# A change to a kernel

A Trainium2 kernel in Tile. Each change is traced through the code before it is run; then its result is given, and at the end why.

## The inputs

From the reference program:

~~~python
D_MODEL = 2048
BATCH = 1
SEQ = 256
DEPTH = 1
N_META = 16
N_HEADS = 8
N_KV_HEADS = 2
HEAD_DIM = 128
ATTN_WIDTH = N_HEADS * HEAD_DIM
KV_WIDTH = N_KV_HEADS * HEAD_DIM
N_IDX_HEADS = 16
IDX_DIM = 64
TOPK_MAX = 256
CONV_WIDTH = D_MODEL // 2
CONV_K = 3
D_FF = 5632
ROPE_THETA = 500000.0
ROT_DIV = 4
Q_BLOCK = 128
EPS = 1e-6
kernel_name = "hybrid_dsa_shortconv_macaron_block"
SPLITS = [ATTN_WIDTH, KV_WIDTH, KV_WIDTH, N_IDX_HEADS * IDX_DIM, IDX_DIM, N_IDX_HEADS,
          CONV_WIDTH, CONV_WIDTH, CONV_WIDTH, D_MODEL, D_MODEL]
IN_COLS = int(sum(SPLITS))
SPLIT_POINTS = [int(v) for v in np.cumsum(SPLITS)[:-1]]
_drawn_inputs = setup_inputs
def setup_inputs(seed: int = 0) -> dict:
    key = jax.random.key(seed)
    ks = jax.random.split(key, 20)
    f32 = jnp.float32
    def w(k, shape, fan_in):
        return jax.random.normal(k, shape, f32) * (fan_in ** -0.5)
    def gain(k, shape):
        return 1.0 + 0.02 * jax.random.normal(k, shape, f32)
    L = DEPTH
    return {
        "x": jax.random.normal(ks[0], (BATCH, SEQ, D_MODEL), f32),
        "meta_tokens": jax.random.normal(ks[1], (N_META, D_MODEL), f32),
        "ffn1_norm_g": gain(ks[2], (L, D_MODEL)),
        "ffn1_w_gate": w(ks[3], (L, D_MODEL, D_FF), D_MODEL),
        "ffn1_w_up": w(ks[4], (L, D_MODEL, D_FF), D_MODEL),
        "ffn1_w_down": w(ks[5], (L, D_FF, D_MODEL), D_FF),
        "mix_norm_g": gain(ks[6], (L, D_MODEL)),
        "w_in": w(ks[7], (L, D_MODEL, IN_COLS), D_MODEL),
        "q_norm_g": gain(ks[8], (L, HEAD_DIM)),
        "k_norm_g": gain(ks[9], (L, HEAD_DIM)),
        "conv_w": w(ks[10], (L, CONV_K, CONV_WIDTH), CONV_K),
        "conv_b": 0.01 * jax.random.normal(ks[11], (L, CONV_WIDTH), f32),
        "w_attn_branch": w(ks[12], (L, ATTN_WIDTH, D_MODEL), ATTN_WIDTH),
        "w_conv_branch": w(ks[13], (L, CONV_WIDTH, D_MODEL), CONV_WIDTH),
        "w_out": w(ks[14], (L, D_MODEL, D_MODEL), D_MODEL),
        "ffn2_norm_g": gain(ks[15], (L, D_MODEL)),
        "ffn2_w_gate": w(ks[16], (L, D_MODEL, D_FF), D_MODEL),
        "ffn2_w_up": w(ks[17], (L, D_MODEL, D_FF), D_MODEL),
        "ffn2_w_down": w(ks[18], (L, D_FF, D_MODEL), D_FF),
    }
def setup_inputs(seed=0):
    import zlib
    import numpy as np
    out = dict(_drawn_inputs(seed))
    spreads = {}
    factors = {'ffn1_norm_g': 4.243,
     'q_norm_g': 84.061,
     'k_norm_g': 27.85,
     'conv_b': 48.138,
     'ffn2_norm_g': 7.819}
    for name, (base, spread) in spreads.items():
        noise = np.random.default_rng([zlib.crc32(name.encode()), seed]).standard_normal(out[name].shape)
        drawn = base * np.exp(spread * noise) if base else spread * noise
        out[name] = __import__('jax').numpy.asarray(drawn.astype(out[name].dtype))
    for name, factor in factors.items():
        out[name] = (out[name] * factor).astype(out[name].dtype)
    return out
~~~

## The kernel

This version passes the check below. Parts that the changes do not touch are left out, as marked.

~~~python
from contextlib import ExitStack
import numpy as np
import concourse.bass as bass
import concourse.tile as tile
from concourse import mybir
from concourse._compat import with_exitstack
F32 = mybir.dt.float32
F32R = mybir.dt.float32r
AF = mybir.ActivationFunctionType
ALU = mybir.AluOpType
AX = mybir.AxisListType
P = 128
D = 2048
KD = D // P
# ... lines 15 to 18 left out
SEQ = 256
META = 16
T = META + SEQ
H = 8
# ... lines 23 to 26 left out
CW = 1024
KC = CW // P
# ... lines 29 to 42 left out
SMALL = 3 * KD + 3 * KC + KC + 2 * HD
# ... lines 44 to 49 left out
WARM = 4, 4, 1
LINE = 64
PITCH = 5 * LINE
LATER = LINE - META
SUB = 1024
# ... lines 55 to 60 stand in the diff
JOBS = 46
LATE_FROM = 4
LATE_EVERY = 6
DOWN_MIXED = {6: (6, 8, 9, 10), 5: (5, 6, 7)}
LAST = 0, 5, 6, 1, 7, 2, 3, 4, 8, 9
RAW = 2048
LAG = dict(
# ... lines 68 to 74 stand in the diff
    return [(i, x) for i in chunks for x in ("ABCD" if i in mixed else "01")]
def down_chunks(g, d):
    return LAST if g and d else range(2 * GROUPS[g])
# ... lines 78 to 83 stand in the diff
        self.loads, self.subs = [], []
        self.raw, self.ready = {}, {}
        self.n_loaded = self.n_split = self.at = 0
        self.blocks, self.waiting, self.steps = [], [], []
        self.first = []
        self.kept, self.done = 0, set()
        self.more, self.turn, self.ahead = [], 0, AHEAD
        self.more_raw, self.n_raw = [], 0
    def add(self, src, n, width, cuts=()):
        per = min(SUB // width, SUB // P)
        g = len(self.loads)
        self.loads.append((src, n * width, cuts))
# ... lines 96 to 116 stand in the diff
                between.pop(0)()
        self.raw[self.n_loaded] = raw
        self.n_loaded += 1
    def load(self, upto, between=(), queues=()):
        between, queues = list(between), list(queues)
        while self.n_loaded < upto:
            self.load_one(between, queues)
    def fill(self):
        while self.n_loaded < min(len(self.loads), self.kept + RAW_BUFS + len(self.more_raw)):
            self.load_one()
# ... lines 127 to 134 stand in the diff
            nc.scalar.activation(hi[:, :n], raw, AF.Copy)
            nc.vector.tensor_sub(lo[:, :n], raw, hi[:, :n].bitcast(F32))
            self.ready[self.n_split] = [
                (hi[:, i * width : (i + 1) * width], lo[:, i * width : (i + 1) * width]) for i in range(kk)
            ]
            self.n_split += 1
            self.done.update(done)
            while self.kept in self.done:
                self.kept += 1
            self.fill()
    def place(self):
        if self.more:
            self.turn = (self.turn + 1) % (SPLIT_BUFS + len(self.more))
            if self.turn < len(self.more):
                return self.more[self.turn]
        return [self.split_pool.tile([P, SUB], F32R, name=n) for n in ("whi", "wlo")]
    def put(self, fn, slot):
        (self.waiting if slot % 2 else self.first).append((self.at + slot // 2, fn))
    def later(self, fn, lag=1, least=0):
        self.waiting.append((max(self.at + lag - 1, least), fn))
    def early(self, fn, lag=1, least=0):
        self.first.append((max(self.at + lag - 1, least), fn))
# ... lines 157 to 161 left out
    def next(self):
        if not self.blocks:
# ... lines 164 to 166 left out
            self.split(self.at + 1 + self.ahead)
# ... lines 168 to 180 left out
def tile_decoder_layer(
# ... lines 182 to 199 left out
    wgu2: bass.AP,
    wd2: bass.AP,
    out: bass.AP,
):
    nc = tc.nc
    const = ctx.enter_context(tc.tile_pool(name="const", bufs=1))
    raw_pool = ctx.enter_context(tc.tile_pool(name="rawp", bufs=RAW_BUFS))
    split_pool = ctx.enter_context(tc.tile_pool(name="splitp", bufs=SPLIT_BUFS))
    tmp = ctx.enter_context(tc.tile_pool(name="tmp", bufs=2))
    psum = ctx.enter_context(tc.tile_pool(name="psum", bufs=MM_BUFS, space=bass.MemoryType.PSUM))
    ctx.enter_context(tc.manual_schedule())
    st = Stream(nc, raw_pool, split_pool)
    def chunks(src, i0, i1, width=P):
        for i in range(i0, i1):
            st.add(src[i], RAW // width, width)
    st.add(wgu1[0], RAW // P, P, (4, 8, 12))
    st.add(wgu1[1], RAW // P, P, (4, 8))
# ... lines 217 to 224 left out
    chunks(wcv, 0, 3 * KC)
    chunks(wgc, 0, KD * 3 // 2, 512)
    chunks(wga, 0, KD * 3 // 2, 512)
    chunks(wo, 0, KD, 512)
    gu = down = 0
    made = []
# ... lines 231 to 241 stand in the diff
            sums = {i: scratch.tile([P, RAW], F32, name=f"sums{down + i}") for i in now}
            made += [(wd2[down + i], x) for i, x in sums.items()]
            for i, name in order(down_chunks(g, d), now):
                st.add_part(name, wd2[down + i], sums.get(i))
# ... lines 246 to 254 left out
    dense = flat[:, : KD * 2 * SEQ].rearrange("p (k i t) -> p k i t", k=KD, i=2)
    beyond = flat[:, KD * 2 * SEQ :].rearrange("p (i c) -> p i c", i=2)
# ... lines 257 to 259 left out
    sums = const.tile([P, 4, 2], F32, name="sums")
# ... lines 261 to 266 left out
    tmp.tile([P, 48], F32, name="fill", bufs=1)
# ... lines 268 to 285 left out
    st.later(tables, 16)
    o = 3 * KD
    gains = [first[:, :KD]] + [small[:, i * KD : (i + 1) * KD] for i in (1, 2)]
    cw = small[:, o : o + 3 * KC].rearrange("p (c k) -> p c k", k=3)
    cb = small[:, o + 3 * KC : o + 4 * KC]
    gq = small[:, o + 4 * KC : o + 4 * KC + HD]
    gk = small[:, o + 4 * KC + HD : o + 4 * KC + 2 * HD]
    def mm_tile(name="mm"):
        return psum.tile([P, 512], F32, name=name, tag="mm")
    def aux_tile(name="aux"):
        return psum.tile([P, 2, 512], F32, name=name, tag="aux", bufs=2)
# ... lines 297 to 303 left out
        nc.tensor.matmul(ps, whi, xhi, start=first, stop=False)
        nc.tensor.matmul(ps, whi, xlo, start=False, stop=False)
# ... lines 306 to 332 left out
    def quads(c, m, x, mixed, chunks, after_mixed, tail=False):
# ... lines 334 to 337 left out
        for i, name in order(chunks, mixed):
# ... lines 339 to 345 left out
            else:
                s1, s2, s3, s4 = (lambda part, q=q, i=i: mixed[i](q, part) for q in range(4))
# ... lines 348 to 353 left out
        at = 0
# ... lines 355 to 377 left out
    def split_into(hi, lo, src):
        nc.scalar.activation(hi, src, AF.Copy)
        nc.vector.tensor_sub(lo, src, hi.bitcast(F32))
    def parts(at):
        return (lambda k, c0=0, c1=T: act[:, k, 0, at + c0 : at + c1]), (
            lambda k, c0=0, c1=T: act[:, k, 1, at + c0 : at + c1]
        )
    def next_act(d, gain, c0, at, by_vector=False):
# ... lines 386 to 393 left out
    def square(d, c0):
        x = h[:, d, c0:]
        to = ssq[d % 2][:, c0:]
        sq = to if d < 2 else tmp.tile([P, T], F32, name="sq")[:, c0:]
        nc.scalar.activation(sq, x, AF.Square)
        if d > 1:
            nc.vector.tensor_add(to, to, sq)
    def rsqrt(dst, src, shape, scale, view=lambda x: x):
        n, m = shape
        v, y, z = (view(tmp.tile([P, T], F32, name=f"rs_{i}", bufs=1)[:n, :m]) for i in "vyz")
        def root():
            nc.vector.tensor_scalar(v, src, scale, EPS, op0=ALU.mult, op1=ALU.add)
            nc.scalar.activation(z, v, AF.Sqrt)
        def inverse():
# ... lines 408 to 411 left out
            nc.vector.tensor_mul(dst, y, z)
        return root, inverse
    def turned(dst, src, rows, cols):
        nc.vector.transpose(dst[rows * 32 : rows * 32 + 32], src[cols * 32 : cols * 32 + 32])
    def norm(row, lag, cols=False):
        box = {}
# ... lines 418 to 434 left out
        st.later(total, lag)
        st.early(across, lag + 1)
        st.later(lambda: box[0][0](), lag + 1)
        st.later(inverse, lag + 2)
    def start_tiles(two, n, xhi, xlo):
        four = [two[i // 2][:, i % 2, :] for i in range(4)]
        for k in range(KD):
            for ps in four:
# ... lines 443 to 465 stand in the diff
        with tc.tile_pool(name="ffn1", bufs=2, reuse_waits="tile") as fp:
            mid = fp.tile([P, FHALF, 2, PITCH], F32R, name="mid", bufs=1)
            i_hi, i_lo = (mid[:, :, i, PITCH - n :] for i in range(2))
            def gate(pg, box):
                box["t"] = fp.tile([P, n], F32, name="t")
                nc.vector.tensor_mul(box["t"], pg[:, :n], R)
            def silu(box):
                box["s"] = fp.tile([P, n], F32, name="s")
                nc.scalar.activation(box["s"], box["t"], AF.Silu)
            def times(pu, box):
                box["v"] = fp.tile([P, n], F32, name="v")
# ... lines 477 to 483 stand in the diff
            for c in range(2):
                for f in range(FHALF):
                    box = {}
                    side = int(c == 0 and f < 2)
                    if side:
                        if f == 0:
                            four = start_tiles(two, n, xhi, xlo)
                        pg, pu = four[2 * f : 2 * f + 2]
# ... lines 492 to 494 left out
                    st.later(lambda pg=pg, box=box: gate(pg, box), 1, least)
                    st.later(lambda box=box: silu(box), 2, least + 1)
                    if not side:
                        fmajor(pu[:, :n], xhi, xlo, KD)
                    st.later(lambda pu=pu, box=box: times(pu, box), 1 + side, least + 1)
                    st.later(lambda f=f, box=box: split_into(i_hi[:, f, :], i_lo[:, f, :], box["v"]), 2 + side, least + 1)
                for d in range(KD):
                    pd = mm_tile("pd")
                    fmajor(pd[:, :n], lambda k: i_hi[:, k, :], lambda k: i_lo[:, k, :], FHALF)
                    st.later(lambda d=d, pd=pd: add_to(h[:, d], pd, 0.5, False))
                    if c == 1:
                        st.later(lambda d=d: (next_act(d, gains[1], 0, LATER), square(d, 0)), 2)
# ... lines 507 to 518 left out
    def move_blocks(x):
        hold = scratch.tile([P, 4, 2, P], F32, name="hold", bufs=2)
        nc.gpsimd.dma_start(hold, x)
        of_quarter = hold.rearrange("(r f) q j c -> q f r (j c)", r=4)
        for q in range(4):
            nc.gpsimd.dma_start(x[q * 32 : q * 32 + 32], of_quarter[q])
    def turned_block(x, f):
        return x[:, :, :, f * 32 : f * 32 + 32].rearrange("p r j b -> p j r b")
    def ffn_tokens():
        with ExitStack() as pools:
            fp = pools.enter_context(tc.tile_pool(name="ffn2", bufs=1, reuse_waits="tile"))
            mid = fp.tile([P, 4 * GROUPS[0], 2, SEQ], F32R, name="mid")
            u = fp.tile([P, 4, 512], F32, name="u")
            order_of = [*FIRST_MIXED, *(i for i in MIXED if i not in FIRST_MIXED)]
            comb = fp.tile([P, 3, 3, 2, P], F32R, name="comb")
            kept = {i: [comb[:, n, q] for q in range(3)] for n, i in enumerate(order_of[:3])}
            written = set()
            def known(key, x):
                assert key in written, key
                return x
            mixed = {
                i: lambda q, part, i=i: known(i, kept[i][q - 1][:, part] if q else halves[:, 2 * i, part, 1])
                for i in MIXED
# ... lines 542 to 544 left out
            st.ahead = AHEAD + len(st.more)
            st.more_raw = [fp.tile([P, RAW], F32, name="raws") for _ in range(MORE_RAW)]
            below = fp.tile([P, min(len(DOWN_MIXED[6]), 3), 3, 2, P], F32R, name="below")
            halves = dense.rearrange("p k i (j t) -> p k i j t", j=2)
# ... lines 549 to 556 left out
            def put(fns, slots):
                for fn, slot in zip(fns, slots, strict=True):
                    st.put(fn, slot)
            def combos(x, i, parts, key):
                y = pool_of_sums()[:, :HALF].rearrange("p (b j t) -> p b j t", b=2, j=2)
                z = pool_of_sums()[:, HALF : 2 * HALF].rearrange("p (q t) -> p q t", q=4)
                x = x[:, 2 * i : 2 * i + 2].bitcast(F32)
                sub, add = nc.vector.tensor_sub, nc.vector.tensor_add
                out = [
                    lambda: add(y, x[:, :, 0], x[:, :, 1]),
                    lambda: add(z[:, 0], y[:, 0, 1], y[:, 1, 1]),
                    lambda: sub(z[:, 1], z[:, 0], y[:, 0, 0]),
                    lambda: sub(z[:, 2], y[:, 0, 0], y[:, 0, 1]),
                    lambda: sub(z[:, 3], y[:, 1, 0], z[:, 1]),
                ]
                q = 0
                for part in parts:
                    n = part.shape[1]
                    out += halves_of(part[:, :, 0], part[:, :, 1], z[:, q : q + n])
                    q += n
                out[-1] = lambda last=out[-1]: (last(), written.add(key))
                return out
            def act_combos(i):
                if i in order_of[:3]:
                    rest = [comb[:, order_of.index(i)]]
                else:
                    kept[i] = [
                        tmp.tile([P, T], F32R, name=f"rs_{n}", bufs=1)[:, : 2 * P].rearrange("p (i t) -> p i t", i=2)
# ... lines 585 to 587 left out
                return combos(halves, i, [halves[:, 2 * i : 2 * i + 1, :, 1], *rest], i)
            spare = []
            extra = fp.tile([P, T], F32R, name="extra")
            def homes(g, n):
                if g or n < 3:
                    return [halves[:, 3 * n : 3 * n + 3, :, 0] if g else below[:, n]]
# ... lines 594 to 597 left out
            def down_combos(g, n, i):
                return combos(middle, i, [middle[:, 2 * i : 2 * i + 1, :, 1], *homes(g, n)], (g, i))
            def down_sum(g, n, i):
                def of(q, part):
                    if not q:
                        return known((g, i), middle[:, 2 * i, part, 1])
                    x = homes(g, n)
                    return known((g, i), x[q - 1][:, 0, part] if len(x) == 3 else x[0][:, q - 1, part])
                return of
            late["x"] = lambda: fp.tile([P, 4, 2, P], F32, name="mt")
            late["done"] = lambda g: written.add(("act", g))
            written.update(("act", g) for g in late["early"])
            root, inverse = rsqrt(rcol[:, 0, :2], sums[:, 0], (P, 2), 1.0 / D)
            def add_up():
                for g in (0, 2):
                    nc.vector.tensor_add(sums[:, g], sums[:, g], sums[:, g + 1])
                nc.vector.tensor_add(sums[:, 0], sums[:, 0], sums[:, 2])
            put((add_up, root, lambda: (inverse(), nc.scalar.activation(rcol[:, 1, :2], rcol[:, 0, :2], AF.Copy, scale=0.5), written.add("rcol"))), LAG["factors"])
            ends = u[:, 0::3]
            def spread(m):
                add = nc.vector.tensor_add
                return (
                    lambda: nc.scalar.activation(u[:, 1], m[1], AF.Copy),
                    lambda: add(u[:, 0], m[6], u[:, 1]),
                    lambda: add(u[:, 2], m[7], u[:, 0]),
                    lambda: add(ends, m[5][:, None, :].to_broadcast([P, 2, 512]), u[:, 0::2]),
                )
# ... lines 625 to 634 left out
            def silu():
                s = gate_of()
                return [
                    lambda j=j: nc.scalar.activation(s[:, j - 1], s[:, j - 1], AF.Silu, scale=known("rcol", rcol[:, 0, j - 1 : j]))
# ... lines 639 to 642 left out
                return [lambda: nc.vector.tensor_mul(s, ends, s)]
            def turn_gated(box):
                s = gate_of()
                def one(j):
                    if j == 0:
# ... lines 648 to 657 stand in the diff
                        lambda x=x, hi=hi, lo=lo: nc.vector.tensor_sub(lo, x(), hi.bitcast(F32)),
                    ]
                return out[::2], out[1::2]
            def split_last(to, m, f, g):
                split_into(to[:, :, 0], to[:, :, 1], m)
                written.update({("mid", g, f, 0), ("mid", g, f, 1)})
            turns = [0]
            def banks():
                sides = []
                for _ in range(2):
                    one, two = mm_tile("one"), mm_tile("two")
                    sides.append((aux_tile("three"), one, two))
# ... lines 670 to 674 left out
            def out_columns(d, j):
                queue = nc.gpsimd if st.n_loaded < len(st.loads) else (nc.sync, nc.scalar)[j - 1]
                queue.dma_start(out[j - 1, :, d * 512 : (d + 1) * 512], ht[d][:, j - 1])
            def half_to(to, x, j):
                scale = known("rcol", rcol[:, 1, j - 1 : j])
                nc.vector.scalar_tensor_tensor(to, x, scale, to, op0=ALU.mult, op1=ALU.add)
            def halves_to(to, x):
                for j in (1, 2):
                    half_to(to[:, j - 1], x[:, j - 1], j)
            def gather_down(d, x, c, last):
                if not last:
                    return [lambda: halves_to(ht[d], x)] + [
                        lambda j=j: half_to(ht[d + 1][:, j - 1], c[j, 1], j) for j in (1, 2)
                    ]
                def one(j, q):
# ... lines 690 to 695 stand in the diff
                    (st.waiting if at % 2 else st.first).append((base + at // 2, fn))
            for g, n in enumerate(GROUPS):
                for f in range(n):
                    box = {}
                    x, c, m = banks()
                    if f == g == 0:
                        for i, *slots in zip(order_of, LAG["act_combos"], LAG["act_split"]):
                            if i in order_of[3:]:
                                st.put(lambda i=i, slots=slots, base=st.at: put_last(i, slots, base), LAG["factors"][-1] + 1)
# ... lines 705 to 713 stand in the diff
                    to = mid[:, 4 * f : 4 * f + 4]
# ... lines 715 to 722 stand in the diff
                    else:
                        put(times(), LAG["last_times"])
                        def turn(r, box=box):
                            if r == 0:
                                box["m"] = fp.tile([P, 4, SEQ], F32, name="mt")
                            turn_columns(box["m"], gate_of(), r)
                        put([lambda r=r: turn(r) for r in range(4)], LAG["last_turn"])
                        st.put(lambda to=to, box=box, f=f, g=g: split_last(to, box["m"], f, g), LAG["last_split"])
                def middle_tokens(k, j, part, g=g):
                    return known(("mid", g, k // 4, j - 1), mid[:, k, part, (j - 1) * P : j * P])
                for q, (i, *slots) in enumerate(zip(DOWN_MIXED[n], LAG["below"], LAG["below_split"])):
                    fns = down_combos(g, q, i)
                    first = fns[0]
                    fns[0] = lambda first=first, i=i, g=g: ([known(("mid", g, i // 2, j), 0) for j in range(2)], first())
                    put(fns, 5 * (slots[0],) + (len(fns) - 5) * (slots[1],))
                for d in (0, 2):
                    x, c, m = banks()
                    every = (*DOWN_MIXED[n], *LAST_MORE)
                    now = {i: down_sum(g, every.index(i), i) for i in down_mixed(g, d)}
                    if g and d:
                        for i, *slots in zip(LAST_MORE, LAG["late_below"], LAG["late_split"]):
                            put(down_combos(g, every.index(i), i), 5 * (slots[0],) + 4 * (slots[1],))
                    def after(m=m, d=d):
                        put(spread(m), LAG["spread"])
                        put([lambda q=q: halves_to(ht[d + q], ends if q else u[:, 1:3]) for q in range(2)], LAG["half"])
                    quads(c, m, middle_tokens, now, down_chunks(g, d), after, g and d)
                    put(gather_down(d, x, c, g == 1), LAG["drain"] if not g else 4 * (0,))
# ... lines 750 to 760 left out
    for d in range(KD):
        st.later(lambda d=d: square(d, 0), 5 + d * 7 // KD)
    ffn_features()
    late = {}
    with ExitStack() as mix:
        a_hi, a_lo = parts(LATER)
        mp = mix.enter_context(tc.tile_pool(name="mix", bufs=1, reuse_waits="tile"))
        small_pool = mix.enter_context(ExitStack())
# ... lines 769 to 777 stand in the diff
        keys = mp.tile([P, 3 * (META + T) + BOTH], F32, name="keys", tag="keys")
        kall = keys[:, : 3 * (META + T)].rearrange("p (g t) -> p g t", g=3)
        acc = keys[:, 3 * (META + T) :]
        zk = [mp.tile([P, G * HD + (NKW if j else HD)], F32, name=f"zk{j}") for j in range(3)]
        steps = st.steps
        def squares(ss, z, nh):
            for i in range(nh):
                junk = mw.tile([P, HD], F32, name="junk", bufs=1)[: z.shape[0]]
                nc.scalar.activation(junk, z[:, i, :], AF.Square, accum_out=ss[:, i : i + 1])
        def scaled(z, rr, nh, gain):
            for i in range(nh):
                nc.scalar.activation(z[:, i, :], z[:, i, :], AF.Copy, scale=rr[:, i : i + 1])
            nc.vector.tensor_mul(z, z, gain[:, None, :].to_broadcast([z.shape[0], nh, HD]))
        def rotation(z, j, rows, nh, half, at):
            cs = rope[:rows, j, at : at + half][:, None, :].to_broadcast([rows, nh, half])
            sn = rope[:rows, j, at + half : at + 2 * half][:, None, :].to_broadcast([rows, nh, half])
            x1, x2 = z[:, :, :half], z[:, :, half : 2 * half]
            t = mw.tile([P, 4, P], F32, name="rot", tag="rot", bufs=1)
            w = [t[:rows, i, : nh * half].rearrange("p (h d) -> p h d", d=half) for i in range(4)]
            def products():
                nc.vector.tensor_mul(w[0], x1, cs)
                nc.vector.tensor_mul(w[1], x2, sn)
                nc.vector.tensor_mul(w[2], x2, cs)
                nc.vector.tensor_mul(w[3], x1, sn)
            def sums():
                nc.vector.tensor_sub(x1, w[0], w[1])
                nc.vector.tensor_add(x2, w[2], w[3])
            return products, sums
# ... lines 806 to 808 left out
        def take(dst, ps, j):
            n = TT[j][1]
            nc.scalar.activation(dst[:n], ps, AF.Copy, scale=rcol[:n, j, :1])
# ... lines 812 to 816 left out
        def visit(*fns):
            return lambda: [fn() for fn in fns]
        def keep(i, ps, rows):
            if i % 3 == 0:
                zf[i // 3] = soft_tile("zf").rearrange("p a t -> p (a t)")[:, : 3 * T].rearrange("p (i t) -> p i t", i=3)
            to = zf[i // 3][:rows, i % 3, :]
            if i < 3:
                nc.scalar.activation(to, ps[:rows, :T], AF.Copy)
            else:
                nc.vector.tensor_mul(to, ps[:, :T], R)
        for i, rows in enumerate((HD, HD, NKW, HD, HD)):
            ps = mm_tile("pkv")
            fmajor(ps[:rows, :T], a_hi, a_lo, KD)
            st.later(lambda i=i, ps=ps, rows=rows: keep(i, ps, rows))
        def kv_turn(j):
            px = aux_tile("pkv")
            for i, rows in enumerate((HD, HD, NKW, HD, HD)):
# ... lines 834 to 838 left out
            st.later(
# ... lines 840 to 844 left out
        def few_turn():
            for q in range(4):
                n = 3 if q < DI // 32 else 2
                to = zk[0].rearrange("p (i c b) -> p c i b", c=4, b=32)[:, q, :n]
                turned(to, zf[0][:, :n, :32], 0, q)
                to = vt[2].rearrange("p (i c b) -> p c i b", c=4, b=32)[:, q]
# ... lines 851 to 905 left out
        def turn(dst, j):
            px = aux_tile("pqt")
            for c in range(8):
                nc.tensor.transpose(
                    px[:, c // 4, c % 4 * P : (c % 4 + 1) * P], zz[j - 1][:, c * P : (c + 1) * P], ident
                )
            st.later(
                lambda: nc.scalar.activation(
                    dst[:, :, (j - 1) * P : j * P], px.rearrange("p a (c t) -> p (a c) t", t=P), AF.Copy
                )
            )
# ... lines 917 to 919 left out
        def qi_steps():
            steps.extend([qi_prep, nothing, visit(*[lambda j=j: turn(qiT, j) for j in (1, 2)]), nothing])
            for g in (0, 2, 4, 6):
                steps.extend([visit(*[lambda g=g, i=i: index(g + i, 1 + i) for i in range(2)]), nothing])
            steps.extend(lambda i=i: top(1, i) for i in range(8))
        st.later(qi_steps)
        def pair_of(px):
            return px[:, :, :BOTH]
        def index(p, lag):
# ... lines 929 to 938 left out
            def after():
                r = soft_tile("relu")
                nc.scalar.activation(r, pair_of(px), AF.Relu)
                for a in range(2):
                    hh = 2 * p + a
                    for j in (1, 2):
                        x = acc[:, SIDE[j]]
                        nc.vector.scalar_tensor_tensor(
                            x, r[:, a, SIDE[j]], zk[j][:, 2 * HD + DI + hh : 2 * HD + DI + hh + 1],
                            cbias[:, SIDE[j]] if hh == 0 else x, op0=ALU.mult, op1=ALU.add,
                        )
            st.later(after, lag)
# ... lines 951 to 955 left out
        def mask():
            a = soft_tile("mask")[:, 0]
            nc.vector.tensor_scalar(a, acc, GONE_CUT, NEG, op0=ALU.is_gt, op1=ALU.mult)
            c = SIDE[2].start
            for to, at, n in ((0, 0, c), (c, c + SEQ, META), (c + META, c, SEQ)):
                nc.vector.tensor_tensor(
                    acc[:, to : to + n], a[:, at : at + n], cbias[:, at : at + n], op=ALU.min
                )
        pw, pT = {}, {}
        def scores(p, lag):
            px = aux_tile("psc")
            for a in range(2):
                hh = 2 * p + a
                for j in (1, 2):
# ... lines 970 to 976 stand in the diff
                    )
            def after():
                s = pw[p] = soft_tile("soft")
                nc.vector.scalar_tensor_tensor(
# ... lines 981 to 998 left out
                st.later(power)
                st.early(share, 3)
            st.later(after, lag)
        def p_turn(p):
# ... lines 1003 to 1005 left out
            for a in range(2):
                for i, at in enumerate((0, c, c + P)):
                    nc.tensor.transpose(px[:, a, i * P : (i + 1) * P], s[:, a, at : at + P], ident)
                nc.tensor.transpose(px[: 2 * META, a, 3 * P :], s[:, a, c - 2 * META : c], ident)
            def after():
                tx = mp.tile([P, 2, 2, SEQ], F32, name=f"pTx{p}", tag=f"zz{p % 2}")
# ... lines 1012 to 1014 left out
                nc.scalar.activation(tx[:, :, 0, :], px[:, :, :SEQ], AF.Copy)
                nc.scalar.activation(tx[:, :, 1, P:], px[:, :, SEQ : SEQ + P], AF.Copy)
# ... lines 1017 to 1019 left out
            st.later(after)
        def values(p0):
            px = aux_tile("ppv")
            for i in range(2):
                p = p0 + i
                tx, tm = pT.pop(p)
                g = 2 * p // (H // G)
                cols = slice(g * HD, (g + 1) * HD)
                ph = px[:, i].rearrange("p (a t) -> p a t", a=2)
                nc.tensor.matmul(ph, vt[0][:, cols], tx[:, :, 0, :], start=True, stop=False)
                nc.tensor.matmul(ph[:, :, TAIL:], vt[1][:, cols], tx[:, :, 1, TAIL:], start=False, stop=False)
# ... lines 1031 to 1036 stand in the diff
            for j in (1, 2):
                z = heads(j, P, H)
                prep += [
                    lambda z=z, j=j: scaled(z, hrr[:, H * (j - 1) : H * j], H, gq),
                    *rotation(z, j, P, H, HD // 8, 0),
                ]
            new = [lambda j=j: squares(hss[:, H * (j - 1) : H * j], heads(j, P, H), H) for j in (1, 2)]
            new += [lambda: h_norm(2 * H)] + [nothing] * max(left - 3, 1)
# ... lines 1045 to 1051 stand in the diff
                new += [
                    visit(lambda p=p: scores(p, 1), lambda p=p: scores(p + 1, 2)), nothing, nothing, nothing, nothing,
                    visit(lambda p=p: p_turn(p), lambda p=p: p_turn(p + 1)), nothing,
                    lambda p=p: values(p), nothing,
                ]
            steps[:] = new
        for i in range(2):
            pq = {j: mm_tile(f"pq{j}") for j in (1, 2)}
            tokens(pq, act_tokens, KD)
            for j in (1, 2):
                st.later(lambda i=i, j=j, ps=pq[j]: take(zz[j - 1][:, i * 512 : (i + 1) * 512], ps, j))
        st.later(q_steps)
        CV0 = META - 2
        NV = SEQ + 2
# ... lines 1066 to 1068 left out
        def conv_x(px):
            t = mw.tile([P, 2, NV], F32, name="cx", bufs=1)
# ... lines 1071 to 1074 left out
        def conv_first(c, t):
            y = mw.tile([P, SEQ], F32, name="cy")
            nc.scalar.activation(
                y, t[:, 1, :SEQ], AF.Identity, scale=cw[:, c, 0:1], bias=cb[:, c : c + 1]
            )
            return y
        def conv_rest(c, t, y):
            for i in (1, 2):
                nc.vector.scalar_tensor_tensor(
                    y, t[:, 1, i : i + SEQ], cw[:, c, i : i + 1], y, op0=ALU.mult, op1=ALU.add
                )
            nc.gpsimd.tensor_mul(y, y, R[:, META:])
        def conv_b(c, pb, y):
# ... lines 1088 to 1095 stand in the diff
            fmajor(px[:, :NV], *wide, KD)
            st.later(lambda px=px, box=box: box.update(x=conv_x(px)))
            fmajor(pcg[:, :NV], *wide, KD)
            st.later(lambda pcg=pcg, box=box: conv_c(pcg, box["x"]))
            st.later(lambda c=c, box=box: box.update(y=conv_first(c, box["x"])), 2)
            st.later(lambda c=c, box=box: conv_rest(c, box["x"], box["y"]), 2)
            paired(pb, narrow, KD)
            st.later(lambda c=c, pb=pb, box=box: conv_b(c, pb, box["y"]))
        while steps:
            steps.pop(0)()
            st.flush()
        jobs = []
        def jobs_pool():
# ... lines 1109 to 1116 stand in the diff
            sg = mp.tile([P, 2, 512], F32, name="sg", tag="vts")
            for j in (1, 2):
                nc.scalar.activation(sg[:, j - 1], pgt[j], AF.Sigmoid, scale=rcol[:, j, :1])
            return sg
        def conv_merge(g, pbr, sg):
            for j in (1, 2):
                nc.vector.tensor_mul(m[g // 2][:, g % 2, j - 1], pbr[j], sg[:, j - 1])
        places = [("c0",), ("c1",), ("zz0", "zz1"), ("tA",)]
        def attn_merge(g, pbr, sg):
# ... lines 1126 to 1128 left out
            mt = mp.tile([P, 4, SEQ], F32, name="mt", tag="keys")
            per = 2 if g == 3 else 1
            for r in range(4):
                st.later(lambda r=r: turn_columns(mt, sg, r), 2 + r // per)
            st.later(lambda: to_ms(g, mt), 2 + 4 // per)
        def to_ms(g, mt):
            tags = places[g]
            n = 4 // len(tags)
            for i, tag in enumerate(tags):
                t = mp.tile([P, n, 2, SEQ], F32R, name=f"ms{4 * g + n * i}", tag=tag)
                split_into(t[:, :, 0], t[:, :, 1], mt[:, n * i : n * (i + 1)])
                ms.update({4 * g + n * i + k: t[:, k] for k in range(n)})
        def conv_out(k, j, part):
            return cs[k // 4][:, k % 4, part, (j - 1) * P : j * P]
        def attn_out(k, j, part):
            return ys[:, k, part, (j - 1) * P : j * P]
        spare = mp.tile([P, 2, 512], F32, name="spare", tag="zz0")
        def turn_h(g, r, q):
            src = h[:, 4 * g : 4 * g + 4, META:].rearrange("p f (j r b) -> p r j f b", j=2, r=4)[:, r]
            dst = (ht[g] if g else spare).rearrange("p j (f q b) -> p q j f b", f=4, q=4)[:, q]
            turned(dst, src, r, q)
        for g in range(4):
            for r in range(4):
                for q in (0, 2):
                    steps.append(lambda g=g, r=r, q=q: (turn_h(g, r, q), turn_h(g, r, q + 1)))
        steps.append(lambda: nc.scalar.activation(ht[0], spare, AF.Copy))
        for branch, merge in ((conv_out, conv_merge), (attn_out, attn_merge)):
            for g in range(4):
# ... lines 1157 to 1159 left out
                st.later(lambda pgt=pgt, box=box: box.update(s=gate(pgt)))
                pbr = {j: mm_tile(f"pbr{j}") for j in (1, 2)}
                tokens(pbr, branch, KC)
                st.later(lambda g=g, pbr=pbr, box=box, merge=merge: merge(g, pbr, box["s"]))
        def add_out(g, po, box):
            for j in (1, 2):
                nc.vector.tensor_add(ht[g][:, j - 1], po[j], ht[g][:, j - 1])
            for j in (1, 2):
                junk = late["junk"]()
                nc.scalar.activation(junk, ht[g][:, j - 1], AF.Square, accum_out=sums[:, g, j - 1 : j])
        late["junk"] = lambda: mp.tile([P, 512], F32, name="junk", tag="vts")
        late["x"] = lambda: mp.tile([P, 4, 2, P], F32, name="mx", tag="keys")
# ... lines 1172 to 1176 left out
        late["done"] = late["early"].add
        def to_act(g, x):
            late["done"](g)
# ... lines 1180 to 1245 left out
def _layout(x, meta_tokens, ffn1_norm_g, ffn1_w_gate, ffn1_w_up, ffn1_w_down, mix_norm_g, w_in, q_norm_g,
            k_norm_g, conv_w, conv_b, w_attn_branch, w_conv_branch, w_out, ffn2_norm_g, ffn2_w_gate,
            ffn2_w_up, ffn2_w_down):
    hh = np.concatenate([meta_tokens, x[0]], 0)
    hh = hh.T.reshape(KD, P, T).transpose(1, 0, 2).reshape(P, -1)
# ... lines 1251 to 1270 left out
    at = np.concatenate([[0], np.cumsum(widths)])
# ... lines 1272 to 1282 left out
def kernel(**inputs):
# ... lines 1284 to 1288 left out
    for name in _INS:
        x = np.ascontiguousarray(laid[name])
        arrays[f"in_{name}_dram"] = x
        args.append(nc.dram_tensor(f"in_{name}_dram", x.shape, mybir.dt.from_np(x.dtype), kind="ExternalInput").ap())
    args.append(nc.dram_tensor("out_0_dram", (SEQ // P, P, D), F32, kind="ExternalOutput").ap())
# ... lines 1294 to 1298 left out
~~~

## The check

Each version is built for the chip and then run in the instruction-level simulator with its race detector on. The run must end, and the outputs must be finite and agree with the reference within bounds. A version can fail by a data race, a semaphore race, a deadlock, NaN or inf, wrong values, a read of memory that it has not written, or a refusal by the build. The simulator fills memory that was never written with NaN and refuses most reads of bytes that still belong to an earlier tile. Tile gives a tile its slot at its first write; tiles of one tag take their slots in the order in which the code first writes them, while other ready work may be reordered; a deadlock over slots is found when the kernel is built.

## Change 1, to the kernel above

~~~diff
--- before.py
+++ after.py
@@ -55,6 +55,11 @@
 HALF = 512
 MIXED = 1, 3, 5, 6
 FIRST_MIXED = 5,
+FIFTH = 4
+CHUNKS = 0, 1, 3, 2, 4, 5, 6, 7
+MID_JOBS = 10
+MID_FROM = 3
+MID_EVERY = 5
 LAST_MORE = 3, 4
 JOBS_FROM = 24
 JOBS_EVERY = 5
@@ -68,7 +73,7 @@
     spread=(0, 0, 1, 1), gather=(0, 0, 0), silu=(1, 1), times=(1,), turn=(1, 1), move=4, hi=(28, 33),
     lo=(28, 33), last_times=(1,), last_turn=(5, 5, 8, 10), last_split=12, half=(3, 3), drain=(2, 4, 3),
     act_combos=(4, 12, 19, 32), factors=(7, 10, 12), out=(1, 1, 5, 17), act_split=(9, 14, 25, 33),
-    below=(12, 17, 22, 30, 34), below_split=(15, 20, 30, 34, 35), late_below=(19, 31),
+    below=(12, 17, 22, 30, 34), below_split=(15, 20, 30, 34, 35), fifth=(5, 5, 7, 7, 9, 11, 11, 13, 13), late_below=(19, 31),
     late_split=(22, 34),
 )
 def order(chunks, mixed):
@@ -78,6 +83,8 @@
 def down_mixed(g, d):
     mixed = (*DOWN_MIXED[GROUPS[g]], *(LAST_MORE if g and d else ()))
     return [i for i in down_chunks(g, d) if i in mixed]
+def every_second(x):
+    return x.rearrange("p (a b c) -> p a b c", a=2, b=2)[:, :, 0]
 class Stream:
     def __init__(self, nc, raw_pool, split_pool):
         self.nc, self.raw_pool, self.split_pool = nc, raw_pool, split_pool
@@ -96,21 +103,35 @@
         at = [0, *cuts, n] if cuts else [*range(0, n, per), n]
         for a, b in zip(at, at[1:]):
             view = lambda a=a, b=b: self.raw[g][:, a * width : b * width]
-            self.subs.append((view, b - a, width, (g,) if b == n else ()))
-    def add_part(self, name, src, made=None):
+            self.subs.append((view, b - a, width, (g,) if b == n else (), None))
+    def add_part(self, name, src, made=None, half=False):
         def load(x):
-            self.loads.append((x, x.shape[1], ()))
+            self.loads.append((x, x.shape[1], ()) if len(x.shape) == 2 else (x, 0, ()))
             return len(self.loads) - 1
         if name in "0A":
             self.own = load(src if name == "0" else src[:, HALF:]), name == "A" and load(made)
-        g = self.own[name in "CD"]
+        own, g = self.own[0], self.own[name in "CD"]
         a, b = {"0": (0, 2), "1": (2, 4), "A": (0, 2), "B": (2, 3), "C": (0, 2), "D": (2, 4)}[name]
-        self.subs.append((lambda: self.raw[g][:, a * HALF : b * HALF], b - a, HALF, (g,) if name in "1BD" else ()))
+        done, ahead = (g,) if name in "1BD" else (), None
+        if half and name in "BC":
+            done = (own,) if name == "C" else ()
+            sums = self.own[1]
+            def ahead():
+                x, y = self.raw[own], self.raw[sums]
+                b11, b21, s2, s3, s4 = x[:, :HALF], x[:, 2 * HALF : 3 * HALF], *(y[:, i * HALF : (i + 1) * HALF] for i in (1, 2, 3))
+                if name == "B":
+                    self.nc.vector.tensor_add(s2, s3, b11)
+                else:
+                    self.nc.vector.tensor_sub(s4, b21, s2)
+        self.subs.append((lambda: self.raw[g][:, a * HALF : b * HALF], b - a, HALF, done, ahead))
     def load_one(self, between=(), queues=()):
         src, n, cuts = self.loads[self.n_loaded]
         self.n_raw = (self.n_raw + 1) % (RAW_BUFS + len(self.more_raw))
         raw = self.more_raw[0] if self.more_raw and not self.n_raw else self.raw_pool.tile([P, RAW], F32, name="raw")
         at = [0, *(c * P for c in cuts), n]
+        if not n:
+            self.nc.sync.dma_start(every_second(raw), src)
+            at = []
         for a, b in zip(at, at[1:]):
             (queues.pop(0) if queues else self.nc.sync).dma_start(raw[:, a:b], src[:, a:b])
             if between:
@@ -127,8 +148,10 @@
     def split(self, upto):
         nc = self.nc
         while self.n_split < min(upto, len(self.subs)):
-            view, kk, width, done = self.subs[self.n_split]
+            view, kk, width, done, ahead = self.subs[self.n_split]
             self.fill()
+            if ahead:
+                ahead()
             raw = view()
             n = kk * width
             hi, lo = self.place()
@@ -231,11 +254,13 @@
     scratch = ctx.enter_context(tc.tile_pool(name="scratch", bufs=1, space=bass.MemoryType.DRAM))
     for g, n in enumerate(GROUPS):
         for f in range(n):
-            now = MIXED if gu else FIRST_MIXED
-            sums = {i: scratch.tile([P, RAW], F32, name=f"made{gu + i}") for i in now}
+            now = [i for i in CHUNKS if i in (*MIXED, FIFTH)] if gu else FIRST_MIXED
+            sums = {
+                i: scratch.tile([P, 2, HALF] if i == FIFTH else [P, RAW], F32, name=f"made{gu + i}") for i in now
+            }
             made += [(wgu2[gu + i], x) for i, x in sums.items()]
-            for i, name in order(range(8), now):
-                st.add_part(name, wgu2[gu + i], sums.get(i))
+            for i, name in order(CHUNKS, now):
+                st.add_part(name, wgu2[gu + i], sums.get(i), i == FIFTH)
             gu += 8
         for d in (0, 2):
             now = down_mixed(g, d)
@@ -443,23 +468,27 @@
                 whi, wlo = st.next()
                 mac(ps[:, :n], whi, wlo, xhi(k), xlo(k), k == 0, k == KD - 1)
         return four
-    def job(pool, bufs, src, to, at, every, touch):
+    def job(place, src, to, at, every, touch):
         box = {}
+        half = len(to.shape) == 3
         def load():
-            box["x"] = pool[0].tile([P, RAW], F32, name="made", bufs=bufs)
+            box["x"] = place()
             if touch:
                 nc.vector.tensor_copy(box["x"][:, :1], ones[:, :1])
-            nc.gpsimd.dma_start(box["x"], src)
+            if half:
+                nc.gpsimd.dma_start(box["x"][:, : 3 * HALF], src[:, : 3 * HALF])
+            else:
+                nc.gpsimd.dma_start(box["x"], src)
         def sums(n):
             b12, b11, b22, b21 = (box["x"][:, i * HALF : (i + 1) * HALF] for i in range(4))
-            to, a, b, op = (
+            dst, a, b, op = (
                 (b22, b22, b12, "sub"), (b12, b12, b11, "sub"), (b11, b22, b11, "add"), (b21, b21, b11, "sub")
             )[n]
-            getattr(nc.vector, f"tensor_{op}")(to, a, b)
+            getattr(nc.vector, f"tensor_{op}")(dst, a, b)
         st.later(load, 1, at)
-        for n in range(4):
+        for n in range(2 if half else 4):
             st.later(lambda n=n: sums(n), 1, at + every + n)
-        st.later(lambda: nc.gpsimd.dma_start(to, box["x"]), 1, at + every + 4)
+        st.later(lambda: nc.gpsimd.dma_start(to, every_second(box["x"]) if half else box["x"]), 1, at + every + 4)
     def ffn_features():
         n = T
         xhi, xlo = parts(LATER)
@@ -477,7 +506,10 @@
                 nc.vector.tensor_mul(box["v"], pu[:, :n], R)
                 nc.vector.tensor_mul(box["v"], box["v"], box["s"])
             for i, (src, to) in enumerate(made[:JOBS]):
-                job([fp], 3, src, to, st.at + JOBS_FROM + i * JOBS_EVERY - 1, JOBS_EVERY, i < 3)
+                job(
+                    lambda: fp.tile([P, RAW], F32, name="made", bufs=3), src, to,
+                    st.at + JOBS_FROM + i * JOBS_EVERY - 1, JOBS_EVERY, i < 3,
+                )
             two = [aux_tile(f"start{i}") for i in range(2)]
             norm(two[0][:, :, T : T + T // 2], 13)
             least = st.at + 14
@@ -648,10 +680,10 @@
                         box["x"] = fp.tile([P, 4, 2, P], F32, name="mt")
                     turn_block(box["x"], s, j)
                 return [lambda j=j: one(j) for j in range(2)]
-            def split_blocks(to, box):
+            def split_blocks(to):
                 out = []
                 for j in range(2):
-                    x = lambda j=j: box["x"][:, :, j].rearrange("p r (f b) -> p f r b", f=4)
+                    x = lambda j=j: moved[:, :, j].rearrange("p r (f b) -> p f r b", f=4)
                     hi, lo = (to[:, :, i, j * P : (j + 1) * P].rearrange("p f (r b) -> p f r b", r=4) for i in range(2))
                     out += [
                         lambda x=x, hi=hi: nc.scalar.activation(hi, x(), AF.Copy),
@@ -690,6 +722,15 @@
                     half_to(ht[d + q][:, j - 1], c[j, q], j)
                     out_columns(d + q, j)
                 return [lambda j=j, q=q: one(j, q) for q in (0, 1) for j in (1, 2)]
+            flat_below = below.rearrange("p n q i t -> p (n q i t)")
+            four = flat_below[:, : 8 * P].rearrange("p (q i t) -> p q i t", q=4, i=2)
+            moved = flat_below[:, 8 * P : 16 * P].bitcast(F32).rearrange("p (r j c) -> p r j c", r=4, j=2)
+            def fifth(q, part):
+                return known("fifth", four[:, q, part])
+            def move_straight(x):
+                for q in range(4):
+                    for r in range(4):
+                        nc.gpsimd.dma_start(moved[q * 32 : q * 32 + 32, r], x[r * 32 : r * 32 + 32, q])
             def put_last(i, slots, base):
                 fns = act_combos(i)
                 for fn, at in zip(fns, 5 * (slots[0],) + 8 * (slots[1],), strict=True):
@@ -705,9 +746,14 @@
                             else:
                                 put(act_combos(i), 5 * (slots[0],) + 4 * (slots[1],))
                     now = {i: mixed[i] for i in (MIXED if f or g else FIRST_MIXED)}
+                    if f or g:
+                        now[FIFTH] = fifth
+                    if f == 1 - g:
+                        written.discard("fifth")
+                        put(combos(halves, FIFTH, [four[:, :1], four[:, 1:]], "fifth"), LAG["fifth"])
                     quads(
                         c, m, lambda k, j, part: known(("act", k // 4), dense[:, k, part, (j - 1) * P : j * P]), now,
-                        range(8), lambda m=m: put(spread(m), LAG["spread"]),
+                        CHUNKS, lambda m=m: put(spread(m), LAG["spread"]),
                     )
                     put(gather(x, c), LAG["gather"])
                     put(silu(), LAG["silu"])
@@ -715,8 +761,8 @@
                     if f < n - 1:
                         put(times(), LAG["times"])
                         put(turn_gated(box), LAG["turn"])
-                        st.put(lambda box=box: move_blocks(box["x"]), LAG["move"])
-                        his, los = split_blocks(to, box)
+                        st.put(lambda box=box: move_straight(box["x"]), LAG["move"])
+                        his, los = split_blocks(to)
                         for j in range(2):
                             st.put(his[j], LAG["hi"][j])
                             st.put(lambda lo=los[j], f=f, g=g, j=j: (lo(), written.add(("mid", g, f, j))), LAG["lo"][j])
@@ -769,9 +815,13 @@
         mw = small_pool.enter_context(tc.tile_pool(name="mixw", bufs=2, reuse_waits="tile"))
         zz = [mp.tile([P, 1024], F32, name=f"zz{j}", tag=f"zz{j}") for j in range(2)]
         qiT = mp.tile([P, 8, SEQ], F32, name="qiT", tag="tA")
-        qT = mp.tile([P, H, SEQ], F32, name="qT", tag="tB")
+        placed = {}
         ys = mp.tile([P, H, 2, SEQ], F32R, name="ys")
-        cs = [mp.tile([P, KC // 2, 2, SEQ], F32R, name=f"cs{i}", tag=f"c{i}") for i in range(2)]
+        for i, (src, to) in enumerate(made[JOBS : JOBS + MID_JOBS]):
+            job(
+                lambda i=i: mp.tile([P, RAW], F32, name="made", tag=("tB", "c1")[i % 2 if i < 6 else 1]), src, to,
+                st.at + MID_FROM + i * MID_EVERY, MID_EVERY, i < 2,
+            )
         vts = mp.tile([P, 4, G * HD], F32, name="vts", tag="vts")
         vt = [vts[:, j] for j in range(3)]
         nc.gpsimd.memset(vt[2], 0.0)
@@ -970,7 +1020,7 @@
                     at = META * (2 - j)
                     nc.tensor.matmul(
                         px[:, a, SIDE[j]],
-                        qT[:, hh, (j - 1) * P : j * P],
+                        placed["qT"][:, hh, (j - 1) * P : j * P],
                         kall[:, hh // (H // G), at : at + SEEN[j]],
                         start=True,
                         stop=True,
@@ -1031,6 +1081,8 @@
                 nc.tensor.matmul(ph[:, :, P + TAIL :], vt[2][:, cols], tm, start=False, stop=True)
                 to = ys[:, 2 * p : 2 * p + 2]
                 st.later(lambda to=to, ph=ph: split_into(to[:, :, 0, :], to[:, :, 1, :], ph), 1 + i)
+        def place_q():
+            placed["qT"] = mp.tile([P, H, SEQ], F32, name="qT", tag="tB")
         def q_steps():
             left = len(steps)
             prep = []
@@ -1045,7 +1097,9 @@
             tops = [lambda i=i: top(2, i) for i in range(8)]
             new += [prep[0], tops[0], prep[1], tops[1], visit(prep[2], tops[2])]
             new += [prep[3], tops[3], prep[4], tops[4], visit(prep[5], tops[5]), tops[6]]
-            new += [visit(*[lambda j=j: turn(qT, j) for j in (1, 2)]), tops[7], mask]
+            new += [visit(
+                place_q, *[lambda j=j: turn(placed["qT"], j) for j in (1, 2)]
+            ), tops[7], mask]
             for i in range(left):
                 new[i] = visit(steps[i], new[i])
             for p in (0, 2):
@@ -1088,8 +1142,11 @@
             t = mw.tile([P, SEQ], F32, name="t", tag="cy")
             joined(t, pb)
             nc.vector.tensor_mul(y, t, y)
+            if c % 4 == 0:
+                cs.append(mp.tile([P, KC // 2, 2, SEQ], F32R, name=f"cs{c // 4}", tag=f"c{c // 4}"))
             to = cs[c // 4][:, c % 4]
             split_into(to[:, 0, :], to[:, 1, :], y)
+        cs = []
         for c in range(KC):
             box = {}
             px, pcg, pb = mm_tile("pxc"), mm_tile("pcg"), mm_tile("pb")
@@ -1109,8 +1166,11 @@
             small_pool.close()
             jobs.append(mix.enter_context(tc.tile_pool(name="jobs", bufs=2, reuse_waits="tile")))
         st.later(jobs_pool, 3)
-        for i, (src, to) in enumerate(made[JOBS:]):
-            job(jobs, 2, src, to, st.at + LATE_FROM + i * LATE_EVERY, LATE_EVERY, i < 2)
+        for i, (src, to) in enumerate(made[JOBS + MID_JOBS :]):
+            job(
+                lambda: jobs[0].tile([P, RAW], F32, name="made", bufs=2), src, to,
+                st.at + LATE_FROM + i * LATE_EVERY, LATE_EVERY, i < 2,
+            )
         m = [mp.tile([P, 2, 2, 512], F32, name=f"m{i}", tag=t) for i, t in enumerate(("tA", "tB"))]
         ms = {}
         def gate(pgt):
~~~

### Trace

1. Hunks in order.
 - Constants FIFTH=4, CHUNKS, MID_JOBS=10, MID_FROM=3, MID_EVERY=5.
 - LAG["fifth"] is added, with nine slots; `every_second` picks blocks 0 and 2 of a raw row.
 - `add_part` gains `half` and an `ahead` callback; `load_one` has a path for n==0; `split` calls `ahead`.
 - `made` gains FIFTH sums of shape [P,2,HALF].
 - `job` takes `place` and has a half form.
 - The ffn1 jobs pass a lambda with bufs=3.
 - `split_blocks` reads `moved`; `four` and `moved` are views of `below`; `move_straight` replaces `move_blocks`.
 - The up units use CHUNKS and the fifth combination.
 - mix: ten jobs on tags tB and c1; qT is placed late (`place_q`); `cs` is created at c%4==0; late jobs start at JOBS+MID_JOBS.

2. Job count. GROUPS has keys 6 and 5 in DOWN_MIXED, so there are 11 up units. `made` gets 1 + 10*5 = 51 from them. The down parts give 4+4+3+5 = 16. The total is 67: 46 + 10 + 11. Before it was 57 = 46 + 11. No job is dropped.

3. Half-job arithmetic. The blocks are b12, b11, b22, b21. n=0 makes b22 = b22-b12 and n=1 makes b12 = b12-b11. Three blocks are loaded, and both ops use only those. The store sends blocks 0 and 2 to [P,2,HALF], so the shapes match. The full job would put s2 = b22-b12+b11 in block 1 and s4 = b21-s2 in block 3.

4. Are blocks 1 and 3 of raw filled before they are read? The load writes blocks 0 and 2. In `own`, which is src[:, HALF:], b11 is block 0 and b21 is block 2. At B, `tensor_add(s2, s3, b11)` writes block 1. At C, `tensor_sub(s4, b21, s2)` writes block 3. C reads blocks 0..1 and D reads 2..3. `own` is released by C rather than B, so b21 stays live for the C callback. The closure holds `own` and `sums` as locals. This agrees with step 3. RAW_BUFS is left out; the callback needs two loads held at once.

5. Do both sides walk chunks in one order? The stream uses `order(CHUNKS, now)` and the quads take CHUNKS with the same membership: {5} in the first unit, {1,3,4,5,6} afterwards. Chunk 3 before chunk 2 needs act group 1 in either order, since k is 4..7. The body of quads is partly left out, but it already accepts the permuted LAST.

6. `four` and `moved`. `below` has 3*3*2*128 = 2304 elements per partition; `four` takes 0..1023 and `moved` takes 1024..2047. combos emits 5+2+2 = 9 functions, against nine slots. The last slot, 13, is at+6. Chunk 4 is reached after 2+4+4+2 = 12 subs, so `known("fifth", ...)` holds. The group-0 down phase overwrites `below` from slot 12 after the last up unit. Group 1 discards the key and rebuilds at f=0; x of chunk 4 is still intact, because the fifth writes its parts to `four` and not into `halves`. The place of `pool_of_sums` is left out.

7. `move_straight`. The old path gave x[q*32+f, r, j, c] = hold[r*32+f, q, j, c]. The new one is `moved[q*32 : q*32+32, r] <- x[r*32 : r*32+32, q]`, which is the same map. The next write of `moved` is a unit of 26 subs later, while its reads end at slot 33, at+16. The values match.

8. mix jobs. The pool is `mp`, with bufs=1. The tag is `("tB", "c1")[i % 2 if i < 6 else 1]`. The conditional yields i%2 for i<6 and 1 otherwise. So tB gets i = 0, 2, 4 and c1 gets i = 1, 3, 5, 6, 7, 8, 9. All tiles are 2048 fp32, as are qT and cs.

 The times, with S = st.at at the loop, come from `st.later(load, 1, at)`, sums at at+5+n and the store at at+9, where at = S+3+5i:
 - i=0: load S+3, store S+12, tB.
 - i=2: load S+13, tB. It is after 12, so the slot is free.
 - i=1: load S+8, store S+17, c1. i=3: load S+18, free.
 - i=3: store S+27. i=5: load S+28, free.
 - i=5: sums from S+33, store S+37, c1.
 - i=6: load S+33, c1.
 
 Does i=6 really start before i=5 ends? Yes: 33 is below 37. `later` keeps the target number, and neither entry is tied to the other. A half job skips two sums but still stores at at+9, so a half i=5 does not help.

9. Following that collision. `place()` for i=6 returns a new tile of tag c1, whose single slot holds tile 5. Its first write is the DMA emitted at S+33 on `nc.gpsimd` (touch is False for i≥2). Tile frees a slot once all accessors of the old tile are done. The last accessor of tile 5 is `nc.gpsimd.dma_start(to, ...)` at S+37. Both DMAs are issued by the same engine, the load first. Any wait sits on the issuing sequencer before dispatch (the Trainium skill's DMA page, "DMA engines do not wait on semaphores"). So the load waits for a store that lies behind it in its own stream. `manual_schedule` is in force, and the order is the emitted one; for a reordering scheduler, too, tiles of one tag are first written in code order. The builder can find this cycle over a slot.

10. Do other jobs show the same pattern? The ffn1 jobs have bufs=3 and spacing 5, so reuse comes 15 later against a lifetime of 9. The late jobs have bufs=2 and spacing 6, so reuse comes 12 later against 10. Alternating tags here gives 10 against 9. Only the stretch i≥6 has one slot at spacing 5 against 9; it repeats for 7 on 6, 8 on 7 and 9 on 8.

11. Remaining places. `cs` tile c1 is first written at c=4. The last store is nominally S+12+45 = S+57, and where c=4 falls in these numbers depends partly on lines left out. qT is placed on tB before `turn`, and `scores` reads placed["qT"] later. m1 takes tB after the scores.

12. Weighing. The weight algebra, the views and the counts hold. The c1 reuse from i=6 on is a circular wait on every schedule, and slot assignment meets it before any value is computed. A refusal for touching a replaced tile is the less likely form of the same fault. The forecast is a deadlock over slots, found in the build.

Verdict before the run: it deadlocks (chance of passing: 5 in 100).

### Result

The version deadlocked.

~~~text
DeadlockException: Deadlock detected!
Tile made_9859 (needed by I-9860, InstDMACopy from kernel.py::481) is waiting for a slot of tag 'c1' of pool 'mix' (bufs=1); all of that tag's slots are held by made_9716.
Tile raw_10051 (needed by I-10052, InstDMACopy from kernel.py::136) is waiting for a slot of tag 'raw' (without tag= or offset=, a tile's tag is its name) of pool 'rawp' (bufs=3); all of that tag's slots are held by raw_10001, raw_9885, raw_9944.
Tile whi_10146 (needed by I-10148, InstActivation from kernel.py::158) is waiting for a slot of tag 'whi' (without tag= or offset=, a tile's tag is its name) of pool 'splitp' (bufs=4); all of that tag's slots are held by whi_10027, whi_10047, whi_10069, whi_10092.
If the tiles on a line above must be live at the same time, raise bufs= for their tag or give some of them another tag.
  line 1354, in kernel: with tile.TileContext(nc) as tc:
~~~

## Trying a fix

Steps 8 and 9 found this fault: `made_9859`, waiting for tag `c1` with `bufs=1` held by `made_9716`, fits job 6 meeting job 5's unfinished store. The `raw` and `whi` lines are likely the stalled stream behind it. Step 10's later pairs need spacing too.

~~~diff
--- before.py
+++ after.py
@@ -820,6 +820,6 @@
         for i, (src, to) in enumerate(made[JOBS : JOBS + MID_JOBS]):
             job(
-                lambda i=i: mp.tile([P, RAW], F32, name="made", tag=("tB", "c1")[i % 2 if i < 6 else 1]), src, to,
-                st.at + MID_FROM + i * MID_EVERY, MID_EVERY, i < 2,
+                lambda i=i: mp.tile([P, RAW], F32, name="made", tag=("tB", "c1")[i % 2 if i < 7 else 1]), src, to,
+                st.at + MID_FROM + (i + max(i - 7, 0)) * MID_EVERY, MID_EVERY, i < 2,
             )
         vts = mp.tile([P, 4, G * HD], F32, name="vts", tag="vts")
~~~

Job 6 moves to `tB`, S+33 to S+42, ahead of `place_q`. On `c1`, jobs 5, 7, 8 and 9 load at S+28, S+38, S+48 and S+58, each one step after the previous store. The last store, S+67, precedes `cs1`, due near S+72 if the left-out index projection takes 16 steps. That margin is the main new risk; the fifth-chunk arithmetic and `pool_of_sums` may still hide a second fault. Chance of passing: 72 in 100.

The patched version passed the check.

The run confirms the tag choice and the new spacing together: no slot deadlock remains and the outputs agree; the patched version was not run on a chip. The patch cures the fault. It gives up part of the early timing: job 8 loads five turns later and job 9 ten. The margin before `cs1` rests on a guess about the left-out index projection; the run shows only that the order was enough.

## Why change 1 failed

The jobs' loads and stores both go out on `nc.gpsimd` in the emitted order, so a job's load on a one-slot tag must stand behind the previous job's store. The held slot is in the message; the turns come from `job`. Before the change no job used `tB` or `c1`, so these lines could not collide; ffn1's three slots and the late pool's two outlast a job's lifetime.

On a chip. The build stops while the instructions are being ordered, so no program exists and nothing reaches a chip.

The trace in hindsight. The forecast was right, by the real cause. Step 8 decided it with the turn table for jobs 5 and 6, and step 9 drew the circular wait from it. Steps 2 and 10 hold when recounted: 67 jobs as 46 + 10 + 11, and reuse distances of 15, 12 and 10 against lifetimes of 9, 10 and 9. Step 12's "on every schedule" is too wide: job 5's store needs nothing from job 6's load, so a scheduler free to reorder ready work could issue the store first. The circle rests on the emitted order that step 9 names; step 9's remark on a reordering scheduler does not close it. Step 6's slot 12 is also off: by `put(fns, 5 * (slots[0],) + (len(fns) - 5) * (slots[1],))` the sums stand at slot 12 and the first writes to `below` at slot 15, which does not touch the verdict.

The result settles that the builder reports this as a slot deadlock. The patched version keeps the half jobs, `four`, `moved` and the late `cs`, and it passes, so the check found no fault in what steps 4 to 7 and 11 examined. Step 11's last store at S+57 belongs to the failing version; in the patched version it is at S+67. Steps 4, 5, 6 and 11 leaned partly on left-out lines: `RAW_BUFS`, the body of `quads`, `pool_of_sums`, and the turn at which c=4 falls.

To carry over. When timed jobs with fixed load and store turns are put on single-slot tags, tabulate load and last-access turns per tag over the whole index range, above all where the tag choice stops alternating. With one slot, a load that stands ahead of the earlier tile's store in the same in-order queue is a circular wait.
